# A change to a kernel

A Trainium2 kernel in Tile for eight cores. Each change is traced through the code before it is run; then its result is given, and at the end why.

## The inputs

From the reference program:

~~~python
D_MODEL = 2048
BATCH = 1
SEQ = 512
DEPTH = 1
DEC_BATCH = 1
DEC_SEQ = 1024
PAST_LEN = 128
HEAD_DIM = 64
N_HEADS_A = 16
N_KV_HEADS_A = 4
GROUP_A = N_HEADS_A // N_KV_HEADS_A
WINDOW = 128
BLOCK = 128
N_HEADS_B = 8
D_A = N_HEADS_A * HEAD_DIM
D_KV_A = N_KV_HEADS_A * HEAD_DIM
D_B = N_HEADS_B * 2 * HEAD_DIM
D_MIX = D_A + D_B
SPLIT_WIDTHS = [D_A, D_KV_A, D_KV_A, D_A, D_B, D_B, D_B, D_B]
D_IN_PROJ = sum(SPLIT_WIDTHS)
SPLIT_POINTS = [int(c) for c in np.cumsum(SPLIT_WIDTHS)[:-1]]
NUM_BUCKETS = 32
MAX_DISTANCE = 128
EPS = 1e-6
kernel_name = "hymba_swa_sink_diffattn_t5bias_encoder"
_drawn_inputs = setup_float32
def setup_float32(seed: int = 0) -> dict:
    key = jax.random.key(0)
    ks = jax.random.split(key, 13)
    f32 = jnp.float32
    return {
        "x_prompt": jax.random.normal(ks[0], (BATCH, SEQ, D_MODEL), f32),
        "x_sample": jax.random.normal(ks[1], (DEC_BATCH, DEC_SEQ, D_MODEL), f32),
        "norm_g": 1.0 + 0.05 * jax.random.normal(ks[2], (DEPTH, D_MODEL), f32),
        "w_in": jax.random.normal(ks[3], (DEPTH, D_MODEL, D_IN_PROJ), f32) * D_MODEL ** -0.5,
        "w_out": jax.random.normal(ks[4], (DEPTH, D_MIX, D_MODEL), f32) * D_MIX ** -0.5,
        "sink": 0.5 * jax.random.normal(ks[5], (DEPTH, N_HEADS_A), f32),
        "lambda_q1": 0.1 * jax.random.normal(ks[6], (DEPTH, HEAD_DIM), f32),
        "lambda_k1": 0.1 * jax.random.normal(ks[7], (DEPTH, HEAD_DIM), f32),
        "lambda_q2": 0.1 * jax.random.normal(ks[8], (DEPTH, HEAD_DIM), f32),
        "lambda_k2": 0.1 * jax.random.normal(ks[9], (DEPTH, HEAD_DIM), f32),
        "subln_g": 1.0 + 0.05 * jax.random.normal(ks[10], (DEPTH, 2 * HEAD_DIM), f32),
        "rel_bias": 0.1 * jax.random.normal(ks[11], (NUM_BUCKETS, N_HEADS_A + N_HEADS_B), f32),
        "final_g": 1.0 + 0.05 * jax.random.normal(ks[12], (D_MODEL,), f32),
    }
def setup_float32(seed=0):
    import zlib
    import numpy as np
    out = dict(_drawn_inputs(seed))
    spreads = {}
    factors = {'sink': 8.0, 'lambda_q1': 6.483, 'lambda_k2': 8.0, 'subln_g': 3.083}
    for name, (base, spread) in spreads.items():
        noise = np.random.default_rng([zlib.crc32(name.encode()), seed]).standard_normal(out[name].shape)
        drawn = base * np.exp(spread * noise) if base else spread * noise
        out[name] = __import__('jax').numpy.asarray(drawn.astype(out[name].dtype))
    for name, factor in factors.items():
        out[name] = (out[name] * factor).astype(out[name].dtype)
    return out
def setup_inputs():
    return {k: jnp.asarray(v).astype(jnp.bfloat16) for k, v in setup_float32(0).items()}
~~~

## The kernel

This version passes the check below.

~~~python
import numpy as np
import ml_dtypes
from concourse import bass, mybir
from concourse.libnrt import PhysicalAddress, get_dma_mask_from_physical, logical_to_physical_core_id
BF = mybir.dt.bfloat16
F32 = mybir.dt.float32
ACTF = mybir.ActivationFunctionType
OP = mybir.AluOpType
AX = mybir.AxisListType
GROUPS = [list(range(8))]
D = 2048
EPS = 1e-6
KB_ = 1024
L_MIN, L_MAX = 1e-20, 1e20
B_MIN, B_MAX = 2e-9, 5e8
def input_shard_spec():
    return {}
def _bucket(rel):
    n = abs(rel)
    if n < 8:
        b = n
    else:
        b = 15
        for lo, hi, v in ((8, 12, 8), (12, 16, 9), (16, 23, 10), (23, 32, 11), (32, 46, 12), (46, 64, 13), (64, 91, 14)):
            if lo <= n < hi:
                b = v
    return b + (16 if rel > 0 else 0)
def _consts():
    oh = np.zeros((32, 512), np.float32)
    mask = np.ones((3, 512), np.float32)
    for i in range(511):
        rel = 255 - i
        oh[_bucket(rel), i] = 1.0
        if abs(rel) > 128:
            mask[0:2, i] = 0.0
    ident = np.eye(128, dtype=np.float32)
    anti = ident[::-1].copy()
    pair = (np.arange(128)[:, None] % 32 == np.arange(128)[None, :] % 32).astype(np.float32) / D
    bf = ml_dtypes.bfloat16
    ohr = np.zeros_like(oh)
    ohr[:, :511] = oh[:, 510::-1]
    amask = np.zeros((3, 512), np.float32)
    amask[mask == 0] = -1e30
    amask[:, :511] = amask[:, 510::-1]
    return oh.astype(bf), mask, ident.astype(bf), anti.astype(bf), pair, ohr.astype(bf), amask
def kernel(tc, ins, outs):
    nc = tc.nc
    oh_np, mask_np, ident_np, anti_np, pair_np, ohr_np, amask_np = _consts()
    c_oh = nc.inline_tensor(oh_np, name="c_oh")
    c_mask = nc.inline_tensor(mask_np, name="c_mask")
    c_id = nc.inline_tensor(ident_np, name="c_id")
    c_anti = nc.inline_tensor(anti_np, name="c_anti")
    c_pair = nc.inline_tensor(pair_np, name="c_pair")
    w_in = ins["w_in"][0]
    w_out = ins["w_out"][0]
    xs = ins["x_sample"][0]
    xp = ins["x_prompt"][0]
    c_ohr = nc.inline_tensor(ohr_np, name="c_ohr")
    c_amask = nc.inline_tensor(amask_np, name="c_amask")
    u_dram = nc.dram_tensor("u_scratch", [3, 512], BF)
    u2_dram = nc.dram_tensor("u2_scratch", [3, 512], BF)
    pidS = nc.sync.partition_id()
    pidV = nc.vector.partition_id()
    with (
        tc.sbuf_pool(name="map", bufs=1) as mp,
        tc.sbuf_pool(name="keep", bufs=1) as kp,
        tc.sbuf_pool(name="work", bufs=2) as wk,
        tc.psum_pool(name="psum", bufs=1) as ps,
    ):
        def mtile(shape, dt, name, off):
            return mp.tile(shape, dt, name=name, offset=off)
        xT = [mtile([128, 8, 8, 128], BF, f"xT{b}", b * 16 * KB_) for b in range(3)]
        Wt = mtile([128, 16, 384], BF, "Wt", 48 * KB_)
        Wg = mtile([128, 16, 448], BF, "Wg", 60 * KB_)
        xown = [mtile([128, 2, 1024], BF, f"xown{b}", (112 + 4 * b) * KB_) for b in range(3)]
        mine = [mtile([128, 8, 128], BF, f"mine{b}", (108, 110, 92)[b] * KB_) for b in range(3)]
        kvg = [mtile([128, 8, 4, 64], BF, "kvg0", 100 * KB_), mtile([128, 8, 4, 64], BF, "kvg1", 104 * KB_),
               kp.tile([128, 8, 4, 64], BF, name="kvg2")]
        WO_OFF = [0, 4, 8, 12, 116, 120, 124, 16, 20, 24, 28, 48, 52, 56, 32, 36]
        man = tc.manual_schedule(engines={mybir.EngineType.PE, mybir.EngineType.Pool, mybir.EngineType.DVE, mybir.EngineType.Activation, mybir.EngineType.SP})
        man.__enter__()
        xsrc = [xs[0:512], xs[512:1024], xp]
        par = pidS % 2
        x2_first = []
        def load_x(b):
            rows = bass.ds((pidS // 2) * 128, 128)
            x2_first[:] = [nc.sync.dma_start(out=xown[b][:, 0, :], in_=xsrc[b][rows, bass.ds(par * 1024, 1024)])]
            nc.sync.dma_start(out=xown[b][:, 1, :], in_=xsrc[b][rows, bass.ds((1 - par) * 1024, 1024)])
        load_x(0)
        ident = kp.tile([128, 128], BF, name="ident")
        nc.scalar.dma_start(out=ident[:], in_=c_id[:, :])
        grow = kp.tile([8, 128], BF, name="grow")
        nc.sync.dma_start(out=grow[:], in_=ins["norm_g"][0].rearrange("(k p) -> k p", p=128)[bass.ds(par * 8, 8), :])
        w_k = w_in.rearrange("(k p) c -> p k c", p=128)
        def load_w(kg):
            sl = slice(kg * 4, kg * 4 + 4)
            o = []
            own = lambda c0: bass.ds(pidS * 128 + c0, 128)
            kv = bass.ds((pidS // 2) * 64 + par * 256 + 1024, 64)
            for dst, src in ((Wt[:, sl, 0:128], own(2560)), (Wt[:, sl, 128:256], own(3584)), (Wt[:, sl, 256:384], own(0)),
                             (Wg[:, sl, 0:128], own(1536)), (Wg[:, sl, 128:256], own(4608)), (Wg[:, sl, 256:384], own(5632)),
                             (Wg[:, sl, 384:448], kv)):
                o.append(nc.sync.dma_start(out=dst, in_=w_k[:, sl, src]))
            return o
        load_w(0)
        oh = mtile([32, 512], BF, "oh", 76 * KB_)
        nc.sync.dma_start(out=oh[:], in_=c_oh[:, :])
        mask = mtile([3, 512], F32, "mask", 77 * KB_)
        nc.sync.dma_start(out=mask[:], in_=c_mask[:, :])
        anti = kp.tile([128, 128], BF, name="anti")
        nc.sync.dma_start(out=anti[:], in_=c_anti[:, :])
        rb = kp.tile([32, 3], BF, name="rb")
        nc.sync.dma_start(out=rb[:, 0:2], in_=ins["rel_bias"][:, bass.ds(pidS * 2, 2)])
        nc.sync.dma_start(out=rb[:, 2:3], in_=ins["rel_bias"][:, bass.ds(pidS + 16, 1)])
        w_after = load_w(2)
        load_w(1)
        load_x(1)
        load_w(3)
        bcon = kp.tile([128, 4], BF, name="bcon")
        lam4 = kp.tile([128, 4, 64], BF, name="lam4")
        subr = kp.tile([128, 128], BF, name="subr")
        pair = kp.tile([128, 128], F32, name="pair")
        def small_consts():
            nc.sync.dma_start(out=bcon[:, 0:1], in_=ins["rel_bias"][15:16, bass.ds(pidS + 16, 1)].partition_broadcast(128))
            nc.sync.dma_start(out=bcon[:, 1:2], in_=ins["rel_bias"][31:32, bass.ds(pidS + 16, 1)].partition_broadcast(128))
            nc.sync.dma_start(out=bcon[:, 2:4], in_=ins["sink"][0:1, bass.ds(pidS * 2, 2)].partition_broadcast(128))
            for i, n in enumerate(("lambda_q1", "lambda_k1", "lambda_q2", "lambda_k2")):
                nc.sync.dma_start(out=lam4[:, i, :], in_=ins[n][0:1, :].partition_broadcast(128))
            nc.sync.dma_start(out=subr[:], in_=ins["subln_g"][0:1, :].partition_broadcast(128))
            nc.sync.dma_start(out=pair[:], in_=c_pair[:, :])
        neghalf = kp.tile([128, 1], F32, name="neghalf")
        nc.vector.memset(neghalf[:], -0.5)
        obs = [kp.tile([128, 129], F32, name=f"ob{i}") for i in range(3)]
        for i in range(3):
            nc.vector.memset(obs[i][:, 128:129], (128 * EPS) ** 0.5)
        gT = kp.tile([128, 8], F32, name="gT")
        pg = ps.tile([128, 8], BF, name="pg", tag="tp")
        nc.tensor.transpose(pg[:], grow[:], ident[0:8, 0:8])
        nc.vector.tensor_copy(gT[:], pg[:])
        mas = [kp.tile([128, 8, 2, 32], BF, name=f"ma{u}") for u in range(6)]
        cm1 = tc.collective(replica_groups=GROUPS, shared_outs=[t[:] for t in xT] + [t[:] for t in mas[:3]] + [t[:] for t in kvg], sems=13)
        cc1 = cm1.__enter__()
        def hold(inst, until, why):
            tc.add_manual_dep(inst, until.name, mybir.DependencyInfo(mybir.DependencyClass.Sync, mybir.DependencyReason.DATA), reason=why)
        def prep_stats(b):
            x2 = xown[b]
            junk = mtile([128, 1024], BF, f"junkA{b}", 124 * KB_)
            junk2 = mtile([128, 1024], BF, f"junkB{b}", 126 * KB_)
            ss = wk.tile([128, 2], F32, name=f"ss{b}", tag="ssx")
            nc.scalar.activation(junk[:], x2[:, 1, :], ACTF.Square, scale=D ** -0.5, accum_out=ss[:, 0:1])
            nc.vector.tensor_tensor_reduce(out=junk2[:], in0=x2[:, 0, :], in1=x2[:, 0, :], scale=1.0 / D, scalar=0.0,
                                           op0=OP.mult, op1=OP.add, accum_out=ss[:, 1:2])
            ms = wk.tile([128, 1], F32, name=f"ms{b}", tag="msx")
            nc.vector.tensor_scalar(ms[:], ss[:, 0:1], ss[:, 1:2], EPS, OP.add, OP.add)
            rr = wk.tile([128, 1], F32, name=f"rr{b}", tag="rrx")
            nc.gpsimd.tensor_tensor(rr[:], ms[:], neghalf[:], OP.pow)
            nc.vector.tensor_scalar(x2[:, 0, :], x2[:, 0, :], rr[:], None, OP.mult)
        def prep_tr(b, qs=(0, 1)):
            x2 = xown[b]
            for q in qs:
                pt = ps.tile([128, 4, 128], BF, name=f"pt{b}{q}", tag="st" if b == 0 else "tp", bufs=2 if b == 0 else 1)
                for k in range(4):
                    kk = 4 * q + k
                    nc.tensor.transpose(pt[:, k, :], x2[:, 0, kk * 128:kk * 128 + 128], ident[:])
                st_ = 2 if b == 0 and q == 0 else 4
                for k0 in range(0, 4, st_):
                    kk = 4 * q + k0
                    ev = nc.vector.tensor_tensor(mine[b][:, kk:kk + st_, :], pt[:, k0:k0 + st_, :],
                                                 gT[:, kk:kk + st_].unsqueeze(2).broadcast_to([128, st_, 128]), OP.mult)
                if b == 0 and q == 1:
                    hold(w_after[0].ins, ev.ins, "weights behind the first gather")
                if b > 0:
                    gather(b, ((4 * q, 4 * q + 4, 2 * b + 1 + q),))
        def gather(b, pieces, after=None):
            incs = []
            for lo, hi, q in pieces:
                incs.append(cc1.remote_dma_broadcast_einops(xT[b][:, :, lo:hi, :], mine[b][:, lo:hi, :], remote_sem=cc1.sems[q],
                                                            repeat="R p k f -> S p R k f"))
                if after is not None:
                    hold(cc1.triggers[-1].ins, after.ins, "second half behind the weights")
            for (lo, hi, q), inc in zip(pieces, incs):
                cc1.wait_inc(cc1.sems[q], inc, acquire=[xT[b][:, :, lo:hi, :]])
        prep_stats(0)
        prep_tr(0)
        gather(0, ((0, 2, 0), (2, 4, 1)))
        E = kp.tile([128, 3, 384], BF, name="E")
        Hk = kp.tile([128, 3, 384], BF, name="Hk")
        ok3 = kp.tile([3, 1], F32, name="ok3")
        okp = kp.tile([128, 1], F32, name="okp")
        allok = kp.tile([128, 8, 1], F32, name="allok")
        flag = kp.tile([1, 1], mybir.dt.int32, name="flag")
        lall = kp.tile([128, 12, 4], F32, name="lall")
        ones = kp.tile([128, 1], F32, name="ones")
        def in_range(out, v, lo, hi, nm, a=None):
            p, f = v.shape[0], v.free_size()
            if a is None:
                a = wk.tile([p, f], F32, name=f"ra{nm}", tag=f"ra{nm}", bufs=1)
            nc.vector.tensor_scalar(a[:], v, lo, None, OP.is_ge)
            nc.vector.scalar_tensor_tensor(a[:], v, hi, a[:], OP.is_le, OP.mult)
            nc.vector.tensor_reduce(out, a[:], AX.X, OP.min)
        def u_table():
            pu = ps.tile([3, 512], F32, name="pu", tag="tp")
            nc.tensor.matmul(pu[:], lhsT=rb[:], rhs=oh[:], start=True, stop=True)
            uf = mtile([3, 512], F32, "uf", 79 * KB_)
            nc.scalar.activation(uf[:], pu[:], ACTF.Exp)
            in_range(ok3[:], uf[:], B_MIN, B_MAX, "u", mtile([3, 512], F32, "rau", 82 * KB_))
            ub = mtile([3, 512], BF, "ub", 81 * KB_)
            nc.vector.tensor_tensor(ub[:], uf[:], mask[:], OP.mult)
            nc.gpsimd.dma_start(out=u_dram[:, :], in_=ub[:])
        def hk_load():
            for h in range(3):
                base = u_dram[h:h + 1, 0:384]
                src = bass.AP(tensor=base.tensor, offset=base.offset, ap=[[1, 128], [1, 384]])
                nc.gpsimd.dma_start(out=Hk[:, h, :], in_=src)
        def e_tables():
            for h in range(3):
                pe = ps.tile([128, 384], F32, name=f"pe{h}", tag="tp")
                nc.tensor.matmul(pe[:], lhsT=anti[:], rhs=Hk[:, h, :], start=True, stop=True)
                nc.vector.tensor_copy(E[:, h, :], pe[:])
        SEQ = [(0, 1024), (1024, 512)]
        qA = kp.tile([128, 1536], BF, name="qA")
        qB = kp.tile([128, 1536], BF, name="qB")
        kB = kp.tile([128, 1536], BF, name="kB")
        kA = kp.tile([128, 1536], BF, name="kA")
        vv = kp.tile([128, 12, 194], BF, name="vv")
        g2 = kp.tile([128, 12, 256], BF, name="g2")
        nc.gpsimd.memset(vv[:, :, 64:65], 1.0)
        nc.gpsimd.memset(vv[:, :, 193:194], 1.0)
        SLOT = {"qB": 0, "kB": 128, "qA": 256}
        QK = {"qA": qA, "qB": qB, "kB": kB}
        KORD = [0, 1, 2, 3, 8, 9, 10, 11, 4, 5, 6, 7, 12, 13, 14, 15]
        def mm_T(acc, b, nm, k):
            nc.tensor.matmul(acc, lhsT=Wt[:, k, SLOT[nm]:SLOT[nm] + 128], rhs=xT[b][:, k // 8:8:2, k % 8, :], start=(k == KORD[0]), stop=(k == KORD[-1]))
        def mm_tok(acc, b, i, k, c0=0, c1=448):
            nc.tensor.matmul(acc, lhsT=xT[b][:, 2 * i + k // 8, k % 8, :], rhs=Wg[:, k, c0:c1], start=(k == KORD[0]), stop=(k == KORD[-1]))
        def ev_T(acc, b, nm):
            nc.scalar.copy(QK[nm][:, b * 512:b * 512 + 512], acc)
        def ev_tok(acc, b, i):
            t = b * 4 + i
            th = wk.tile([128, 2, 128], F32, name=f"th{t}", tag="th")
            gsrc = bass.AP(tensor=acc.tensor, offset=acc.offset, ap=[acc.ap[0], [256, 2], [1, 128]])
            nc.scalar.activation(th[:], gsrc, ACTF.Tanh, scale=0.5)
            nc.vector.scalar_tensor_tensor(g2[:, t, :].rearrange("p (s c) -> p s c", s=2), th[:], 1.0, gsrc, OP.add, OP.mult)
            nc.gpsimd.tensor_tensor(g2[:, t, 128:256], g2[:, t, 128:256], sub4[:], OP.mult)
            nc.vector.tensor_copy(vv[:, t, 65:193], acc[:, 128:256])
        def kv_send(b, srcs):
            kvm = wk.tile([128, 4, 64], BF, name=f"kvm{b}", tag="kvm", bufs=2)
            for dst, src in srcs:
                nc.vector.tensor_copy(kvm[:, dst, :], src)
            inc = cc1.remote_dma_broadcast_einops(kvg[b][:], kvm[:], remote_sem=cc1.sems[10 + b], repeat="R p t d -> S p R t d")
            cc1.wait_inc(cc1.sems[10 + b], inc, acquire=[kvg[b][:]])
        KD = {}
        def kv_recv(b):
            sl = (pidV // 2) * 2
            kd = wk.tile([128, 4, 2, 64], BF, name=f"kd{b}", tag="kd", bufs=1)
            nc.vector.tensor_copy(kd[:], kvg[b][:, bass.ds(sl, 1), :, :].rearrange("p r t d -> p (r t) d").unsqueeze(2).broadcast_to([128, 4, 2, 64]))
            nc.vector.tensor_copy(vv[:, 4 * b:4 * b + 4, 0:64], kvg[b][:, bass.ds(sl + 1, 1), :, :].rearrange("p r t d -> p (r t) d"))
            KD[b] = kd
        def tr_k(b):
            kd = KD[b]
            pk = ps.tile([128, 4, 128], BF, name=f"pk{b}", tag="tp")
            for i in range(4):
                nc.tensor.transpose(pk[:, i, :], kd[:, i, :, :].rearrange("p a d -> p (a d)"), ident[:])
            nc.vector.tensor_copy(kA[:, b * 512:b * 512 + 512], pk[:].rearrange("p t c -> p (t c)"))
        PB = {}
        PBOFF = [76, 80, 84, 88, 92, 96, 100, 112]
        def b_scores(s, kb, q0):
            t0, n = SEQ[s]
            nb = n // 128
            if q0 == 0:
                if s == 1:
                    PB[s, kb] = mtile([128, 2, 512], BF, f"PBp{kb}", (104 + 2 * kb) * KB_)
                else:
                    PB[s, kb] = mtile([128, 2, 1024], BF, f"PBs{kb}", PBOFF[kb] * KB_)
            pb = PB[s, kb]
            if True:
                st = ps.tile([128, 2, 512], F32, name=f"stB{s}{kb}{q0}", tag="st", bufs=2)
                for c in range(2):
                    nc.tensor.matmul(st[:, c, :], lhsT=kB[64 * c:64 * c + 64, t0 + kb * 128:t0 + kb * 128 + 128],
                                     rhs=qB[64 * c:64 * c + 64, t0 + q0:t0 + q0 + 512], start=True, stop=True)
                a, z = q0 // 128, q0 // 128 + 4
                segs = [(a, min(z, kb - 1), bconf[:, 1:2]), (max(a, kb - 1), min(z, kb + 2), None), (max(a, kb + 2), z, bconf[:, 0:1])]
                for lo, hi, bias in segs:
                    if lo >= hi:
                        continue
                    o = pb[:, :, lo * 128:hi * 128]
                    i_ = st[:, :, lo * 128 - q0:hi * 128 - q0]
                    if bias is None:
                        nc.scalar.activation(o, i_, ACTF.Exp, scale=0.125)
                        j0 = (lo - kb + 1) * 128
                        w = (hi - lo) * 128
                        nc.vector.tensor_tensor(o, o, E[:, 2:3, j0:j0 + w].broadcast_to([128, 2, w]), OP.mult)
                    else:
                        nc.scalar.activation(o, i_, ACTF.Exp, scale=0.125, bias=bias)
        PA = {}
        def a_scores(s, kb):
            t0, n = SEQ[s]
            nb = n // 128
            lo, hi = max(0, kb - 1), min(nb, kb + 2)
            w = (hi - lo) * 128
            j0 = (lo - kb + 1) * 128
            st = ps.tile([128, 2, 512], F32, name=f"stA{s}{kb}", tag="st", bufs=2)
            for h in range(2):
                nc.tensor.matmul(st[:, h, 0:w], lhsT=kA[64 * h:64 * h + 64, t0 + kb * 128:t0 + kb * 128 + 128],
                                 rhs=qA[64 * h:64 * h + 64, t0 + lo * 128:t0 + hi * 128], start=True, stop=True)
            pa = wk.tile([128, 2, 384], BF, name=f"PA{s}{kb}", tag="PA", bufs=8)
            PA[s, kb] = (pa, lo)
            nc.scalar.activation(pa[:, :, 0:w], st[:, :, 0:w], ACTF.Exp, scale=0.125)
            nc.vector.tensor_tensor(pa[:, :, 0:w], pa[:, :, 0:w], E[:, 0:2, j0:j0 + w], OP.mult)
        def new_mT(u):
            return wk.tile([128, 8, 2, 32], BF, name=f"mT{u}", tag="mT", bufs=3)
        MX = {}
        def pv_block(s, qb, tag="pv"):
            t0, n = SEQ[s]
            nb = n // 128
            t = t0 // 128 + qb
            nbuf = 1 if tag == "pv" else 2
            if tag == "st":
                pv = ps.tile([128, 2, 512], F32, name=f"pv{t}", tag=tag, bufs=2)[:, 0, :]
            else:
                pv = ps.tile([128, 512], F32, name=f"pv{t}", tag=tag, bufs=nbuf)
            kbs = list(range(max(0, qb - 1), min(nb, qb + 2)))
            for h in range(2):
                for kb in kbs:
                    pa, lo = PA[s, kb]
                    j = (qb - lo) * 128
                    nc.tensor.matmul(pv[:, 129 * h:129 * h + 65], lhsT=pa[:, h, j:j + 128], rhs=vv[:, t0 // 128 + kb, 0:65],
                                     start=(kb == kbs[0]), stop=(kb == kbs[-1]))
            for c in range(2):
                for kb in range(nb):
                    nc.tensor.matmul(pv[:, 194 + 129 * c:323 + 129 * c], lhsT=PB[s, kb][:, c, qb * 128:qb * 128 + 128],
                                     rhs=vv[:, t0 // 128 + kb, 65:194], start=(kb == 0), stop=(kb == nb - 1))
            nc.vector.tensor_tensor(lall[:, t, :], pv[:, 64:452:129], es4[:], OP.add)
            pv_tail(t, pv)
        def pv_tail(t, pv):
            rc = wk.tile([128, 4], F32, name=f"rc{t}", tag="rc", bufs=4)
            nc.vector.reciprocal(rc[:], lall[:, t, :])
            nc.vector.tensor_tensor(rc[:], rc[:], mul4[:], OP.mult)
            t1 = wk.tile([128, 128], F32, name=f"t1{t}", tag="t1")
            nc.scalar.activation(t1[:], pv[:, 194:322], ACTF.Copy, scale=rc[:, 2:3])
            ob = obs[t % 3]
            nc.vector.scalar_tensor_tensor(ob[:, 0:128], pv[:, 323:451], rc[:, 3:4], t1[:], OP.mult, OP.add)
            mx = wk.tile([128, 256], BF, name=f"mx{t}", tag="mx")
            for h in range(2):
                nc.vector.scalar_tensor_tensor(mx[:, 64 * h:64 * h + 64], pv[:, 129 * h:129 * h + 64], rc[:, h:h + 1],
                                               g2[:, t, 64 * h:64 * h + 64], OP.mult, OP.mult)
            oj = wk.tile([128, 129], BF, name=f"oj{t}", tag="oj")
            sB = wk.tile([128, 1], F32, name=f"sB{t}", tag="sB", bufs=4)
            nc.scalar.activation(oj[:], ob[:], ACTF.Square, scale=128 ** -0.5, accum_out=sB[:])
            rB = wk.tile([128, 1], F32, name=f"rB{t}", tag="rB", bufs=4)
            nc.gpsimd.tensor_tensor(rB[:], sB[:], neghalf[:], OP.pow)
            MX[t] = (mx, ob, rB)
        def tr_m(t, mT):
            mx, ob, rB = MX[t]
            nc.vector.scalar_tensor_tensor(mx[:, 128:256], ob[:, 0:128], rB[:], g2[:, t, 128:256], OP.mult, OP.mult)
            pm = ps.tile([128, 2, 128], BF, name=f"pm{t}", tag="tp")
            for a in range(2):
                nc.tensor.transpose(pm[:, a, :], mx[:, 128 * a:128 * a + 128], ident[:])
            qi = t % 2
            nc.vector.tensor_copy(mT[:, 4 * qi:4 * qi + 4, :, :].rearrange("p s a t -> p a s t"),
                                  pm[:].rearrange("p a (s t) -> p a s t", s=4))
        def a2a(u, mT):
            cc, sem = (cc1, 7 + u) if u < 3 and not CC2 else (CC2[-1], 6 + u)
            inc = cc.remote_dma_broadcast_einops(mas[u][:], mT[:], remote_sem=cc.sems[sem], rearrange="R p S a t -> S p R a t")
            cc.wait_inc(cc.sems[sem], inc, acquire=[mas[u][:]])
        CC2 = []
        accs = []
        accs.append(ps.tile([128, 512], F32, name="ip0", tag="mm", bufs=2))
        accs.append(ps.tile([128, 512], F32, name="ip1", tag="mm", bufs=2))
        s0 = ps.tile([128, 2, 512], F32, name="ip2", tag="st", bufs=2)
        s1 = ps.tile([128, 2, 512], F32, name="ip3", tag="st", bufs=2)
        a6 = ps.tile([128, 512], F32, name="ip6", tag="pv")
        views = [accs[0][:], accs[1][:], s0[:, 0, :], s0[:, 1, :], s1[:, 0, :], s1[:, 1, :], a6[:]]
        for j, k in enumerate(KORD):
            for i, nm in enumerate(("qB", "kB", "qA")):
                mm_T(views[i], 0, nm, k)
            for i in range(4):
                mm_tok(views[3 + i][:, 0:448], 0, i, k)
            if j == 0:
                u_table()
                gather(0, ((4, 8, 2),), w_after[4])
                hk_load()
            if j == 8:
                prep_stats(1)
            if j == 9:
                prep_tr(1, (0,))
            if j == 10:
                prep_tr(1, (1,))
                small_consts()
                load_x(2)
                hold(x2_first[0].ins, cc1.triggers[-1].ins, "last block behind the second gather")
        fgb = kp.tile([128, 512], BF, name="fgb")
        xres = kp.tile([128, 6, 512], BF, name="xres")
        def out_consts():
            for j in range(4):
                hs = slice(32 * j, 32 * j + 32)
                cs = slice(512 * j, 512 * j + 512)
                nc.sync.dma_start(out=fgb[hs, :], in_=ins["final_g"][cs].unsqueeze(0).partition_broadcast(32))
                nc.sync.dma_start(out=xres[hs, 0:4, :], in_=xs.rearrange("(u t) c -> t u c", u=4)[bass.ds(pidS * 32, 32), :, cs])
                nc.sync.dma_start(out=xres[hs, 4:6, :], in_=xp.rearrange("(u t) c -> t u c", u=2)[bass.ds(pidS * 32, 32), :, cs])
        sub4 = kp.tile([128, 128], BF, name="sub4")
        nc.vector.tensor_scalar(sub4[:], subr[:], 0.4, None, OP.mult)
        for i, nm in enumerate(("qB", "kB", "qA")):
            ev_T(views[i], 0, nm)
        kv_send(0, [(i, views[3 + i][:, 384:448]) for i in range(4)])
        for i in range(4):
            ev_tok(views[3 + i], 0, i)
        out_consts()
        bconf = kp.tile([128, 2], F32, name="bconf")
        nc.vector.tensor_copy(bconf[:], bcon[:, 0:2])
        es4 = kp.tile([128, 4], F32, name="es4")
        nc.vector.memset(es4[:], 0.0)
        nc.scalar.activation(es4[:, 0:2], bcon[:, 2:4], ACTF.Exp)
        lj = kp.tile([128, 64], F32, name="lj")
        ls = kp.tile([128, 2], F32, name="ls")
        for i in range(2):
            nc.vector.tensor_tensor_reduce(out=lj[:], in0=lam4[:, 2 * i, :], in1=lam4[:, 2 * i + 1, :], scale=1.0, scalar=0.0,
                                           op0=OP.mult, op1=OP.add, accum_out=ls[:, i:i + 1])
        nc.scalar.activation(ls[:], ls[:], ACTF.Exp)
        mul4 = kp.tile([128, 4], F32, name="mul4")
        nc.vector.memset(mul4[:, 0:2], 0.5)
        nc.vector.memset(mul4[:, 2:3], 1.0)
        nc.vector.tensor_tensor(mul4[:, 3:4], ls[:, 1:2], ls[:, 0:1], OP.subtract)
        nc.vector.tensor_scalar(mul4[:, 3:4], mul4[:, 3:4], -0.2, None, OP.add)
        w_ok = w_out.rearrange("(k p) c -> p k c", p=128)
        WO = {}
        def load_wo(lo, hi):
            t = mtile([128, hi - lo, 2048], BF, f"wo{lo}", WO_OFF[lo] * KB_)
            nc.sync.dma_start(out=t[:], in_=w_ok[:, lo:hi, :])
            for kc in range(lo, hi):
                WO[kc] = t[:, kc - lo, :]
        KVB = {}
        def groups(b):
            out = []
            def half(box, mk, one, fin, hf):
                def go():
                    if hf == 0:
                        box.append(mk())
                    for k in KORD[8 * hf:8 * hf + 8]:
                        one(box[0][:], k)
                    if hf == 1:
                        fin(box[0][:])
                return go
            for nm in ("kB", "qB", "qA"):
                box = []
                mk = lambda nm=nm: ps.tile([128, 512], F32, name=f"ac{nm}{b}", tag="mm", bufs=2)
                for hf in range(2):
                    out.append(half(box, mk, lambda a, k, nm=nm: mm_T(a, b, nm, k), lambda a, nm=nm: ev_T(a, b, nm), hf))
            for hf in range(2):
                def kv_half(hf=hf, box=KVB.setdefault(b, [])):
                    if hf == 0:
                        box.append(ps.tile([128, 4, 64], F32, name=f"akv{b}", tag="mm", bufs=2))
                    for i in (2 * hf, 2 * hf + 1):
                        for k in KORD:
                            mm_tok(box[0][:, i, :], b, i, k, 384, 448)
                    if hf == 1:
                        kv_send(b, [(slice(0, 4), box[0][:])])
                out.append(kv_half)
            for i in range(4):
                box = []
                mk = lambda i=i: ps.tile([128, 512], F32, name=f"at{b}{i}", tag="mm", bufs=2)
                for hf in range(2):
                    out.append(half(box, mk, lambda a, k, i=i: mm_tok(a[:, 0:384], b, i, k, 0, 384), lambda a, i=i: ev_tok(a, b, i), hf))
            return out
        def run(groups_, fills):
            for i, g in enumerate(groups_):
                g()
                for f in fills.get(i, ()):
                    f()
        B = lambda s, kb, q0=0: (lambda: b_scores(s, kb, q0))
        A = lambda s, kb: (lambda: a_scores(s, kb))
        TK = lambda b: (lambda: tr_k(b))
        KR = lambda b: (lambda: kv_recv(b))
        run(groups(1), {
            1: [e_tables, B(0, 0)],
            2: [B(0, 1)],
            3: [B(0, 2), lambda: prep_stats(2)],
            4: [KR(0), TK(0), B(0, 3)],
            5: [A(0, 0), B(0, 0, 512), lambda: prep_tr(2, (0,))],
            6: [A(0, 1), B(0, 1, 512), lambda: prep_tr(2, (1,))],
            7: [B(0, 2, 512)],
            8: [A(0, 2), B(0, 3, 512)],
            9: [B(0, 4)],
            10: [B(0, 4, 512), lambda: load_wo(0, 2)],
            11: [KR(1), TK(1), B(0, 5), A(0, 3), lambda: load_wo(2, 4)],
            12: [B(0, 5, 512), A(0, 4), lambda: load_wo(4, 7)],
            13: [B(0, 6), A(0, 5)],
            14: [B(0, 6, 512), B(0, 7)],
            15: [B(0, 7, 512), A(0, 6)],
        })
        mTs = [new_mT(u) for u in range(6)]
        PV = lambda s, qb, tag="pv": (lambda: pv_block(s, qb, tag))
        TM = lambda t, mT: (lambda: tr_m(t, mT))
        def SEND(b, mT):
            return lambda: a2a(b, mT)
        run(groups(2), {
            0: [PV(0, 0), lambda: load_wo(7, 9)],
            1: [A(0, 7), lambda: load_wo(9, 11)],
            2: [TM(0, mTs[0]), PV(0, 1)],
            4: [TM(1, mTs[0]), SEND(0, mTs[0]), PV(0, 2)],
            5: [PV(0, 3), lambda: load_wo(11, 14)],
            6: [TM(2, mTs[1]), B(1, 0)],
            7: [PV(0, 4), TM(3, mTs[1]), SEND(1, mTs[1])],
            8: [B(1, 1)],
            9: [TM(4, mTs[2]), PV(0, 5), KR(2)],
            10: [B(1, 2), TK(2)],
            11: [TM(5, mTs[2]), SEND(2, mTs[2]), PV(0, 6)],
            12: [B(1, 3), A(1, 0)],
            13: [PV(0, 7), A(1, 1)],
            14: [TM(6, mTs[3]), A(1, 2)],
            15: [A(1, 3)],
        })
        load_wo(14, 15)
        load_wo(15, 16)
        man.__exit__(None, None, None)
        YOFF = [40, 60, 68, 76, 84, 92]
        YA = [mtile([128, 8, 512], BF, f"yall{u}", YOFF[u] * KB_) for u in range(6)]
        PY = {}
        def op_part(u, lo, hi):
            if lo == 0:
                PY[u] = ps.tile([128, 512], F32, name=f"py{u}", tag="mm", bufs=2)
            py, ma = PY[u], mas[u]
            for kc in range(lo, hi):
                a, r = kc // 8, kc % 8
                for j in range(4):
                    nc.tensor.matmul(py[32 * j:32 * j + 32, :], lhsT=ma[:, r, a, :], rhs=WO[kc][:, j * 512:j * 512 + 512],
                                     start=(kc == 0), stop=(kc == 15), tile_position=(0, 32 * j))
        FIN = {}
        def op_fin(u):
            py = PY[u]
            z = wk.tile([128, 512], F32, name=f"z{u}", tag="z")
            zj = wk.tile([128, 512], BF, name=f"zj{u}", tag="zj")
            zs = wk.tile([128, 1], F32, name=f"zs{u}", tag="zs")
            nc.vector.tensor_tensor(z[:], py[:], xres[:, u, :], OP.add)
            nc.scalar.activation(zj[:], z[:], ACTF.Square, accum_out=zs[:])
            FIN[u] = (z, zs)
        ZR = {}
        def op_out(u):
            z, zs = FIN[u]
            pz = ps.tile([128, 1], F32, name=f"pz{u}", tag="tp")
            nc.tensor.matmul(pz[:], lhsT=pair[:], rhs=zs[:], start=True, stop=True)
            zr = wk.tile([128, 1], F32, name=f"zr{u}", tag="zr")
            zm = wk.tile([128, 1], F32, name=f"zm{u}", tag="zm")
            nc.vector.tensor_scalar(zm[:], pz[:], EPS, None, OP.add)
            nc.gpsimd.tensor_tensor(zr[:], zm[:], neghalf[:], OP.pow)
            ZR[u] = zr
        def op_send(u):
            z, zr = FIN[u][0], ZR[u]
            y = wk.tile([128, 512], BF, name=f"y{u}", tag="y")
            nc.vector.scalar_tensor_tensor(y[:], z[:], zr[:], fgb[:], OP.mult, OP.mult)
            yall = YA[u]
            cc = CC2[-1]
            o = outs[1][0][u * 256:u * 256 + 256] if u < 4 else outs[0][0][(u - 4) * 256:(u - 4) * 256 + 256]
            if True:
                for arm in tc.SwitchCoreId([mybir.EngineType.Pool, mybir.EngineType.SP], n=256):
                    rank = arm.logical % 8
                    node = arm.node_id_4 & 1
                    first = arm.logical % 128 - rank
                    phys = [logical_to_physical_core_id(first + r, node, trn_type="TRN2") for r in range(8)]
                    to = PhysicalAddress.from_phys(phys[0])
                    cc.remote_dma(yall[:, rank, :], y[:], remote_sem=cc.sems[u], pid=to.pnc, routing_id=to.rid,
                                  dma_engine_mask=get_dma_mask_from_physical(phys[rank], phys[0]))
                    if rank == 0:
                        total = sum(bin(get_dma_mask_from_physical(p, phys[0])).count("1") for p in phys)
                        cc.wait_inc(cc.sems[u], total, acquire=[yall[:]])
                        for j in range(4):
                            nc.sync.dma_start(out=o.rearrange("(r t) c -> t r c", t=32)[:, :, j * 512:j * 512 + 512], in_=yall[32 * j:32 * j + 32, :, :])
        cm1.__exit__(None, None, None)
        cm2 = tc.collective(replica_groups=GROUPS, shared_outs=[t[:] for t in YA] + [t[:] for t in mas[3:]] + [allok[:]], sems=13)
        CC2.append(cm2.__enter__())
        man = tc.manual_schedule(engines={mybir.EngineType.PE, mybir.EngineType.Pool, mybir.EngineType.DVE, mybir.EngineType.Activation, mybir.EngineType.SP})
        man.__enter__()
        OP_ = lambda u, lo: (lambda: op_part(u, lo, lo + 2))
        FI = lambda u: (lambda: op_fin(u))
        OU = lambda u: (lambda: op_out(u))
        OS = lambda u: (lambda: op_send(u))
        def check_local():
            nc.vector.memset(ones[:], 1.0)
            in_range(okp[:], lall[:].rearrange("p t m -> p (t m)"), L_MIN, L_MAX, "l")
            nc.vector.tensor_tensor(okp[0:3, :], okp[0:3, :], ok3[:], OP.mult)
            inc = CC2[0].remote_dma_broadcast_einops(allok[:], okp[:], remote_sem=CC2[0].sems[12], repeat="R p f -> S p R f")
            CC2[0].wait_inc(CC2[0].sems[12], inc, acquire=[allok[:]])
        def check_all():
            oks = wk.tile([128, 1], F32, name="oks", tag="oks", bufs=1)
            nc.vector.tensor_reduce(oks[:], allok[:].rearrange("p r f -> p (r f)"), AX.X, OP.add)
            pf = ps.tile([1, 1], F32, name="pf", tag="tp")
            nc.tensor.matmul(pf[:], lhsT=oks[:], rhs=ones[:], start=True, stop=True)
            nc.vector.tensor_scalar(flag[:], pf[:], 1023.5, None, OP.is_lt)
        run([OP_(u, lo) for u in range(6) for lo in range(0, 16, 2)], {
            0: [TM(7, mTs[3]), SEND(3, mTs[3])],
            3: [PV(1, 0)],
            6: [PV(1, 1, "st")],
            8: [FI(0)],
            10: [TM(8, mTs[4]), PV(1, 2)],
            12: [OU(0)],
            13: [TM(9, mTs[4]), SEND(4, mTs[4]), PV(1, 3, "st")],
            15: [OS(0)],
            16: [FI(1)],
            17: [TM(10, mTs[5])],
            19: [OU(1)],
            20: [TM(11, mTs[5]), SEND(5, mTs[5])],
            22: [OS(1)],
            23: [check_local],
            33: [check_all],
            24: [FI(2)],
            27: [OU(2)],
            30: [OS(2)],
            32: [FI(3)],
            35: [OU(3)],
            38: [OS(3)],
            40: [FI(4)],
            43: [OU(4)],
            46: [OS(4)],
            47: [FI(5), OU(5), OS(5)],
        })
        man.__exit__(None, None, None)
        cm2.__exit__(None, None, None)
        unsafe = nc.values_load(flag[0:1, 0:1], min_val=0, max_val=1)
        with tc.If(unsafe != 0):
            ohr = mtile([32, 512], BF, "ohr", 100 * KB_)
            nc.sync.dma_start(out=ohr[:], in_=c_ohr[:, :])
            amask = mtile([3, 512], F32, "amask", 101 * KB_)
            nc.sync.dma_start(out=amask[:], in_=c_amask[:, :])
            pu = ps.tile([3, 512], F32, name="pu2", tag="tp")
            nc.tensor.matmul(pu[:], lhsT=rb[:], rhs=ohr[:], start=True, stop=True)
            ub = mtile([3, 512], BF, "ub2", 103 * KB_)
            nc.vector.tensor_tensor(ub[:], pu[:], amask[:], OP.add)
            nc.sync.dma_start(out=u2_dram[:, :], in_=ub[:])
            Hk2 = mtile([128, 3, 384], BF, "Hk2", 104 * KB_)
            Fb = mtile([128, 3, 384], F32, "Fb", 108 * KB_)
            for h in range(3):
                base = u2_dram[h:h + 1, 0:384]
                nc.sync.dma_start(out=Hk2[:, h, :], in_=bass.AP(tensor=base.tensor, offset=base.offset, ap=[[1, 128], [1, 384]]))
            for h in range(3):
                pe = ps.tile([128, 384], F32, name=f"pf{h}", tag="tp")
                nc.tensor.matmul(pe[:], lhsT=anti[:], rhs=Hk2[:, h, :], start=True, stop=True)
                nc.vector.tensor_copy(Fb[:, h, :], pe[:])
            sinkf = mtile([128, 2], F32, "sinkf", 113 * KB_)
            nc.vector.tensor_copy(sinkf[:], bcon[:, 2:4])
            sc = mtile([128, 1024], F32, "sc", 100 * KB_)
            pp = mtile([128, 1024], BF, "pp", 104 * KB_)
            ppT = mtile([128, 8, 128], BF, "ppT", 106 * KB_)
            def safe_block(s, qb):
                t0, n = SEQ[s]
                nb, t = n // 128, t0 // 128 + qb
                qs = slice(t0 + qb * 128, t0 + qb * 128 + 128)
                pv = ps.tile([128, 512], F32, name=f"spv{t}", tag="pv")
                for m in range(4):
                    is_a, i = m < 2, m % 2
                    rows = slice(64 * i, 64 * i + 64)
                    st = ps.tile([128, 2, 512], F32, name=f"sst{t}{m}", tag="st", bufs=2)
                    stf = st[:].rearrange("p a f -> p (a f)")
                    a, z = max(0, qb - 1), min(nb, qb + 2)
                    lo, hi = (a, z) if is_a else (0, nb)
                    q_, k_ = (qA, kA) if is_a else (qB, kB)
                    for f0 in range(lo * 128, hi * 128, 512):
                        f1 = min(f0 + 512, hi * 128)
                        nc.tensor.matmul(stf[:, f0 - lo * 128:f1 - lo * 128], lhsT=q_[rows, qs], rhs=k_[rows, t0 + f0:t0 + f1], start=True, stop=True)
                    w = (hi - lo) * 128
                    cs = lambda x, y: slice((x - lo) * 128, (y - lo) * 128)
                    nc.vector.scalar_tensor_tensor(sc[:, cs(a, z)], stf[:, cs(a, z)], 0.125,
                                                   Fb[:, i if is_a else 2, (a - qb + 1) * 128:(z - qb + 1) * 128], OP.mult, OP.add)
                    for x, y, col in ((lo, a, 0), (z, hi, 1)):
                        if x < y:
                            nc.vector.tensor_scalar(sc[:, cs(x, y)], stf[:, cs(x, y)], 0.125, bconf[:, col:col + 1], OP.mult, OP.add)
                    mx_ = wk.tile([128, 2], F32, name=f"smx{t}{m}", tag="smx")
                    nc.vector.tensor_reduce(mx_[:, 0:1], sc[:, 0:w], AX.X, OP.max)
                    if is_a:
                        nc.vector.tensor_tensor(mx_[:, 0:1], mx_[:, 0:1], sinkf[:, i:i + 1], OP.max)
                    nc.vector.tensor_scalar(mx_[:, 0:1], mx_[:, 0:1], -1.0, None, OP.mult)
                    nc.scalar.activation(pp[:, 0:w], sc[:, 0:w], ACTF.Exp, bias=mx_[:, 0:1], accum_out=lall[:, t, m:m + 1])
                    if is_a:
                        nc.scalar.activation(mx_[:, 1:2], sinkf[:, i:i + 1], ACTF.Exp, bias=mx_[:, 0:1])
                        nc.vector.tensor_tensor(lall[:, t, m:m + 1], lall[:, t, m:m + 1], mx_[:, 1:2], OP.add)
                    for kb in range(lo, hi):
                        pt = ps.tile([128, 128], BF, name=f"spt{t}{m}{kb}", tag="tp")
                        nc.tensor.transpose(pt[:], pp[:, cs(kb, kb + 1)], ident[:])
                        nc.vector.tensor_copy(ppT[:, kb - lo, :], pt[:])
                    vs = slice(0, 65) if is_a else slice(65, 194)
                    off = 129 * i + (0 if is_a else 194)
                    for kb in range(lo, hi):
                        nc.tensor.matmul(pv[:, off:off + vs.stop - vs.start], lhsT=ppT[:, kb - lo, :], rhs=vv[:, t0 // 128 + kb, vs],
                                         start=(kb == lo), stop=(kb == hi - 1))
                pv_tail(t, pv)
            cm3 = tc.collective(replica_groups=GROUPS, shared_outs=[x[:] for x in YA] + [x[:] for x in mas], sems=12)
            CC2.append(cm3.__enter__())
            for u in range(6):
                mT = new_mT(10 + u)
                for qi in range(2):
                    t = 2 * u + qi
                    safe_block(0 if t < 8 else 1, t % 8)
                    tr_m(t, mT)
                a2a(u, mT)
            for u in range(6):
                op_part(u, 0, 16)
                op_fin(u)
                op_out(u)
                op_send(u)
            cm3.__exit__(None, None, None)
~~~

## The check

Each version is built for the chip and then run in the instruction-level simulator with its race detector on. The run must end, and the outputs must be finite and agree with the reference within bounds. A version can fail by a data race, a semaphore race, a deadlock, NaN or inf, wrong values, a read of memory that it has not written, or a refusal by the build. The simulator fills memory that was never written with NaN and refuses most reads of bytes that still belong to an earlier tile. Tile gives a tile its slot at its first write; tiles of one tag take their slots in the order in which the code first writes them, while other ready work may be reordered; a deadlock over slots is found when the kernel is built.

## Change 1, to the kernel above

~~~diff
--- before.py
+++ after.py
@@ -237,7 +237,7 @@
             nc.scalar.copy(QK[nm][:, b * 512:b * 512 + 512], acc)
         def ev_tok(acc, b, i):
             t = b * 4 + i
-            th = wk.tile([128, 2, 128], F32, name=f"th{t}", tag="th")
+            th = wk.tile([128, 2, 128], F32, name=f"th{t}", tag="th", bufs=2)
             gsrc = bass.AP(tensor=acc.tensor, offset=acc.offset, ap=[acc.ap[0], [256, 2], [1, 128]])
             nc.scalar.activation(th[:], gsrc, ACTF.Tanh, scale=0.5)
             nc.vector.scalar_tensor_tensor(g2[:, t, :].rearrange("p (s c) -> p s c", s=2), th[:], 1.0, gsrc, OP.add, OP.mult)
@@ -380,6 +380,8 @@
                 u_table()
                 gather(0, ((4, 8, 2),), w_after[4])
                 hk_load()
+            if j == 12:
+                e_tables()
             if j == 8:
                 prep_stats(1)
             if j == 9:
@@ -432,68 +434,105 @@
         KVB = {}
         def groups(b):
             out = []
-            def half(box, mk, one, fin, hf):
+            def quarter(box, mk, one, fin, q):
                 def go():
-                    if hf == 0:
+                    if q == 0:
                         box.append(mk())
-                    for k in KORD[8 * hf:8 * hf + 8]:
+                    for k in KORD[4 * q:4 * q + 4]:
                         one(box[0][:], k)
-                    if hf == 1:
+                    if q == 3:
                         fin(box[0][:])
                 return go
+            for i in range(4):
+                def kv_quarter(i=i, box=KVB.setdefault(b, [])):
+                    if i == 0:
+                        box.append(ps.tile([128, 4, 64], F32, name=f"akv{b}", tag="mm", bufs=2))
+                    for k in KORD:
+                        mm_tok(box[0][:, i, :], b, i, k, 384, 448)
+                    if i == 3:
+                        kv_send(b, [(slice(0, 4), box[0][:])])
+                out.append((0.53, 0.0, kv_quarter))
             for nm in ("kB", "qB", "qA"):
                 box = []
                 mk = lambda nm=nm: ps.tile([128, 512], F32, name=f"ac{nm}{b}", tag="mm", bufs=2)
-                for hf in range(2):
-                    out.append(half(box, mk, lambda a, k, nm=nm: mm_T(a, b, nm, k), lambda a, nm=nm: ev_T(a, b, nm), hf))
-            for hf in range(2):
-                def kv_half(hf=hf, box=KVB.setdefault(b, [])):
-                    if hf == 0:
-                        box.append(ps.tile([128, 4, 64], F32, name=f"akv{b}", tag="mm", bufs=2))
-                    for i in (2 * hf, 2 * hf + 1):
-                        for k in KORD:
-                            mm_tok(box[0][:, i, :], b, i, k, 384, 448)
-                    if hf == 1:
-                        kv_send(b, [(slice(0, 4), box[0][:])])
-                out.append(kv_half)
+                for q in range(4):
+                    out.append((1.05, 0.48 * (q == 3), quarter(box, mk, lambda a, k, nm=nm: mm_T(a, b, nm, k), lambda a, nm=nm: ev_T(a, b, nm), q)))
             for i in range(4):
                 box = []
                 mk = lambda i=i: ps.tile([128, 512], F32, name=f"at{b}{i}", tag="mm", bufs=2)
-                for hf in range(2):
-                    out.append(half(box, mk, lambda a, k, i=i: mm_tok(a[:, 0:384], b, i, k, 0, 384), lambda a, i=i: ev_tok(a, b, i), hf))
+                for q in range(4):
+                    out.append((0.79, 0.27 * (q == 3), quarter(box, mk, lambda a, k, i=i: mm_tok(a[:, 0:384], b, i, k, 0, 384), lambda a, i=i: ev_tok(a, b, i), q)))
             return out
         def run(groups_, fills):
             for i, g in enumerate(groups_):
                 g()
                 for f in fills.get(i, ()):
                     f()
+        def plan(groups_, units, events, t_act):
+            t, free, todo = 0.0, [t_act, t_act], list(units)
+            done = {}
+            def more(limit):
+                nonlocal t, t_act
+                while todo:
+                    ready = [u for u in todo if u[0] in done and done[u[0]] + u[1] <= t]
+                    if not ready or min(free) > limit:
+                        return
+                    u = ready[0]
+                    todo.remove(u)
+                    u[4]()
+                    b = free.index(min(free))
+                    t = max(t, free[b]) + u[2]
+                    t_act = max(t_act, t + 0.25) + u[3]
+                    free[b] = t_act + 0.25
+            done[None] = 0.0
+            for i, (pe, act, g) in enumerate(groups_):
+                g()
+                t += pe
+                if act:
+                    t_act = max(t_act, t + 0.25) + act
+                done[i] = t + 1.0
+                for name, f in events.get(i, ()):
+                    f()
+                    done[name] = t + 1.0
+                more(t)
+            while todo:
+                assert min(free) < 1e6
+                t = max(t, min(free))
+                for u in todo:
+                    assert u[0] in done, u[:2]
+                t = max(t, min(done[u[0]] + u[1] for u in todo))
+                more(max(t, min(free)))
         B = lambda s, kb, q0=0: (lambda: b_scores(s, kb, q0))
         A = lambda s, kb: (lambda: a_scores(s, kb))
         TK = lambda b: (lambda: tr_k(b))
         KR = lambda b: (lambda: kv_recv(b))
-        run(groups(1), {
-            1: [e_tables, B(0, 0)],
-            2: [B(0, 1)],
-            3: [B(0, 2), lambda: prep_stats(2)],
-            4: [KR(0), TK(0), B(0, 3)],
-            5: [A(0, 0), B(0, 0, 512), lambda: prep_tr(2, (0,))],
-            6: [A(0, 1), B(0, 1, 512), lambda: prep_tr(2, (1,))],
-            7: [B(0, 2, 512)],
-            8: [A(0, 2), B(0, 3, 512)],
-            9: [B(0, 4)],
-            10: [B(0, 4, 512), lambda: load_wo(0, 2)],
-            11: [KR(1), TK(1), B(0, 5), A(0, 3), lambda: load_wo(2, 4)],
-            12: [B(0, 5, 512), A(0, 4), lambda: load_wo(4, 7)],
-            13: [B(0, 6), A(0, 5)],
-            14: [B(0, 6, 512), B(0, 7)],
-            15: [B(0, 7, 512), A(0, 6)],
-        })
+        half = lambda gs: [lambda a=gs[i], b=gs[i + 1]: (a[2](), b[2]()) for i in range(0, len(gs), 2)]
+        ucost = lambda s, kb, q0: 0.95 + 0.2 * ((q0 // 128 < kb - 1) + (q0 // 128 + 4 > kb + 2))
+        bu = lambda kb, q0, dep: (dep, 0.0, 0.53, ucost(0, kb, q0), B(0, kb, q0))
+        au = lambda kb, dep: (dep, 0.0, 0.4, 0.8, A(0, kb))
+        units = [bu(kb, 0, None) for kb in range(4)] + [bu(4, 0, 7)] + [au(kb, "k0") for kb in range(3)]
+        units += [bu(0, 512, 11), bu(1, 512, 11), bu(5, 0, 7), bu(2, 512, 11), bu(3, 512, 11), bu(6, 0, 7), au(3, "k1"), bu(7, 0, 7)]
+        units += [bu(4, 512, 11), au(4, "k1"), bu(5, 512, 11), au(5, "k1"), bu(6, 512, 11), au(6, "k1"), bu(7, 512, 11)]
+        W_ = lambda lo, hi: ("w", lambda: load_wo(lo, hi))
+        plan(groups(1), units, {
+            8: [("r", KR(0))],
+            9: [("k0", TK(0))],
+            10: [("p", lambda: prep_stats(2))],
+            13: [("p", lambda: prep_tr(2, (0,)))],
+            14: [("p", lambda: prep_tr(2, (1,)))],
+            16: [("r", KR(1))],
+            17: [("k1", TK(1))],
+            18: [W_(0, 2)],
+            22: [W_(2, 4)],
+            26: [W_(4, 7)],
+        }, 2.5)
+        man.__exit__(None, None, None)
         mTs = [new_mT(u) for u in range(6)]
         PV = lambda s, qb, tag="pv": (lambda: pv_block(s, qb, tag))
         TM = lambda t, mT: (lambda: tr_m(t, mT))
         def SEND(b, mT):
             return lambda: a2a(b, mT)
-        run(groups(2), {
+        run(half(groups(2)), {
             0: [PV(0, 0), lambda: load_wo(7, 9)],
             1: [A(0, 7), lambda: load_wo(9, 11)],
             2: [TM(0, mTs[0]), PV(0, 1)],
@@ -512,7 +551,6 @@
         })
         load_wo(14, 15)
         load_wo(15, 16)
-        man.__exit__(None, None, None)
         YOFF = [40, 60, 68, 76, 84, 92]
         YA = [mtile([128, 8, 512], BF, f"yall{u}", YOFF[u] * KB_) for u in range(6)]
         PY = {}
~~~

### Trace

1. The diff, hunk by hunk.
 - `ev_tok`: tag `th` gets an explicit `bufs=2`.
 - Block-0 loop: `e_tables()` is now called at `j == 12`; it touches PSUM tag `tp`, `Hk`, `anti` and `E`.
 - `groups`: quarters replace halves, the kv group comes first, and entries become tuples `(pe, act, fn)`. Tag `mm`, `kvg[b]`, sems 10+b.
 - `plan`: a new emitter that places score units by a time estimate. It reaches `PB`, `PA`, `st`, `kA`, `qA`, `qB`, `kB`.
 - Block-1 events: `KR`, `TK`, `prep_stats(2)`, `prep_tr(2)` and `load_wo` move to new indices. They touch `mine[2]`, `xown[2]`, `xT[2]` and `wo` tiles.
 - `man.__exit__` moves up to just after `plan`; block 2 runs `half(groups(2))` with old fill indices.

2. Tag `th`. The pool is `tc.sbuf_pool(name="work", bufs=2)`, so the explicit 2 equals the default. Nothing moves.

3. `e_tables` at `j == 12`. Are `Hk` and a `tp` slot available? `u_table` and `hk_load` are emitted at `j == 0`, so `Hk` has its writer first. `tp` has one slot; `pu`, `ptb` tiles of block 1 and then `pe0..2` are first written in that order, and each is read by an earlier DVE or ScalarE instruction. The Pool DMA behind `hk_load` waits only for `u_dram` and for the held second gather, which waits for a weight DMA. None of these waits for PE at `j >= 12`. E is written before the first `b_scores`. Closed.

4. `groups(1)` indices. Four kv quarters are 0..3, kB is 4..7, qB 8..11, qA 12..15, token groups 16..31. Dependency 7 is the end of kB, 11 the end of qB. `au(3..6)` depend on `k1`, event 17, after qA's end at 15. `box=KVB.setdefault(b, [])` yields the same list for all four quarters, and `i == 0` appends before use. `kd` has one slot: `TK(0)` at 9 reads kd0 before `KR(1)` at 16 writes kd1. Operand readiness is in order.

5. `PB` creation: `if q0 == 0` creates the tile. Could a `512` unit precede it? `B(5,0)` depends on 7 and stands earlier in the list than `B(5,512)`, which depends on 11; since `more` takes `ready[0]`, the creator comes first, for each kb. No KeyError.

6. Fixed offsets. `PBOFF = [76, 80, 84, 88, 92, 96, 100, 112]`, each tile `[128, 2, 1024]` BF, 4 KiB per partition. PBs4 is thus 92..96 KiB. `mine` offsets are `(108, 110, 92)`, `[128, 8, 128]` BF being 2 KiB, so `mine[2]` is 92..94 KiB. The two overlap. In the earlier schedule `prep_tr(2)` stood at 5 and 6 and `B(0, 4)` at 9, so mine2 was filled and sent before PBs4 was first written. Which comes first now? `prep_tr(2)` is at events 13 and 14; `B(0,4)` must be located by running `plan`.

7. `plan` by hand, `t_act = 2.5`, `free = [2.5, 2.5]`.
 - Groups 0..3 add 0.53 each: t = 2.12; no unit, since min(free) 2.5 exceeds t.
 - Group 4: t = 3.17. B(0,0) is emitted: t = 3.70, t_act = 3.95 + 1.15 = 5.10, free[0] = 5.35. B(0,1): t = 4.23, t_act = 6.25, free[1] = 6.50. Limit 3.17 stops it.
 - Group 5: t = 5.28 < 5.35, none.
 - Group 6: t = 6.33. B(0,2): t = 6.86, t_act = 8.26, free[0] = 8.51.
 - Group 7: t = 7.91, t_act = 8.74, done[7] = 8.91. B(0,3): t = 8.44, t_act = 9.89, free[1] = 10.14.
 - Group 8: t = 9.49, `KR(0)` emitted. min(free) = 8.51 is within the limit, done[7] = 8.91 <= 9.49, so the first ready unit is `bu(4, 0, 7)`: B(0,4) is emitted here.
 So PBs4 is first written at group 8, five groups before mine2's first write.

8. Consequence under Tile's slot rule. PBs4 takes 92..96 KiB at its first write. Its release follows all its accessors, and these include the `pv_block(0, qb)` matmuls, `lhsT=PB[s, kb][...]` with kb = 4, emitted in block 2. The DVE write `mine[b][:, kk:kk + st_, :]` at event 13 must wait for that release. Can PV run without that DVE write? B(0,4,512) depends on 11, and the DVE multiply of its middle segment (`max(4, 3)` to `min(8, 6)`, blocks 4 and 5) is needed by PV. Is that unit emitted before event 13? In the list it stands after A(0..2), B(0), B(1), B(5,0), B(2), B(3), B(6,0), A(3), B(7,0). A(3) needs `k1` at 17, yet a ready later unit can overtake it; even so, ten units (A three, B seven) lie before it and could not all pass between groups 9 and 12 at two slots in flight, each about 0.8 to 1.15 of `t_act`. It is therefore emitted after event 13.

9. The cycle. Inside the manual schedule DVE keeps the written order: mine2's evacuation, then the later E multiplies for PBs4's second half. The Trainium skill on PSUM says the VectorE queue is strict FIFO. Evacuation waits for release of PBs4; release waits for PV; PV waits for the E multiply, which is queued on DVE behind the evacuation. Moving `man.__exit__` does not open it, as both DVE instructions lie within the manual part.

10. Does the other assignment help, with PBs4 waiting for mine2 because mine2's `mtile` call stands earlier? Then B(0,4,0) waits for mine2's write and send. Its kb = 4, q0 = 0 segment `max(0, 3)`..`min(4, 6)` has a DVE multiply ahead of the evacuation on the same queue, so that blocks as well. Both directions close a loop.

11. Remaining places. PBs6 (100..104) overlays kvg0, whose reader `KR(0)` is emitted at group 8 before B(0,6). `load_wo(4, 7)` at 116..128 stands at event 26, after mine2's preparation read xown2. In block 2, qA is entries 6 and 7, yet `load_wo(11, 14)` (48..60 KiB, all of Wt) remains at entry 5. Its DMA waits for Wt's last matmul, and no matmul of block 2 reads those rows of WO, so it only comes late. B(1,0) at 6 follows qB's end at 5; A(1,0) at 12 follows qA and `TK(2)`. These hold.

12. Weighing. The Wt overlay is harmless by ordering. The PBs4 and mine2 overlay inverts a needed order on a fixed address, with both DVE writes held in program order; it is certain on every schedule, and no value is produced before it. The forecast is a deadlock over the 92 KiB bytes, found when the kernel is built.

Verdict before the run: it deadlocks (chance of passing: 4 in 100).

### Result

The version deadlocked.

~~~text
concourse.bass_interp.DeadlockException: Deadlock detected!
Tile wo7_950 (needed by I-951, InstDMACopy from kernel.py::431) is waiting for a slot of tag 'offset=16384 bytes=8192 bufs=1 align_bytes=32' of pool 'map' (bufs=1); live tiles on the bytes of that tag's free slots: xT1_111.
Tile wo9_994 (needed by I-995, InstDMACopy from kernel.py::431) is waiting for a slot of tag 'offset=24576 bytes=8192 bufs=1 align_bytes=32' of pool 'map' (bufs=1); live tiles on the bytes of that tag's free slots: xT1_111.
Tile wo11_1158 (needed by I-1159, InstDMACopy from kernel.py::431) is waiting for a slot of tag 'offset=49152 bytes=12288 bufs=1 align_bytes=32' of pool 'map' (bufs=1); all of that tag's slots are held by Wt_113.
Tile wo14_1506 (needed by I-1507, InstDMACopy from kernel.py::431) is waiting for a slot of tag 'offset=32768 bytes=4096 bufs=1 align_bytes=32' of pool 'map' (bufs=1); live tiles on the bytes of that tag's free slots: xT2_112.
Tile wo15_1508 (needed by I-1509, InstDMACopy from kernel.py::431) is waiting for a slot of tag 'offset=36864 bytes=4096 bufs=1 align_bytes=32' of pool 'map' (bufs=1); live tiles on the bytes of that tag's free slots: xT2_112.
Tile wo4_835 (needed by I-836, InstDMACopy from kernel.py::431) is waiting for a slot of tag 'offset=118784 bytes=12288 bufs=1 align_bytes=32' of pool 'map' (bufs=1); live tiles on the bytes of that tag's free slots: xown2_117.
Tile mine2_120 (needed by I-675, InstTensorTensor from kernel.py::168) is waiting for a slot of tag 'offset=94208 bytes=2048 bufs=1 align_bytes=32' of pool 'map' (bufs=1); live tiles on the bytes of that tag's free slots: PBs4_602.
Tile pt21_686 (needed by I-687, InstMatmult from kernel.py::164) is waiting for a slot of tag 'tp' of pool 'psum' (bufs=1); all of that tag's slots are held by pt20_670.
Tile pv1_1010 (needed by I-1011, InstMatmult from kernel.py::327) is waiting for a slot of tag 'pv' of pool 'psum' (bufs=1); all of that tag's slots are held by pv0_914.
[cut]
~~~

## Trying a fix

Steps 6 to 9 already find it: `mine2_120`, needed by I-675 at offset 94208 (92 KiB), waits for the live `PBs4_602`. A repair must emit both B(0, 4) units after the last `prep_tr(2)` event. In the same way wo11 at offset 49152 precedes Wt's last readers, now entries 6 and 7, so it moves to 7.

~~~diff
--- before.py
+++ after.py
@@ -511,7 +511,7 @@
         bu = lambda kb, q0, dep: (dep, 0.0, 0.53, ucost(0, kb, q0), B(0, kb, q0))
         au = lambda kb, dep: (dep, 0.0, 0.4, 0.8, A(0, kb))
-        units = [bu(kb, 0, None) for kb in range(4)] + [bu(4, 0, 7)] + [au(kb, "k0") for kb in range(3)]
+        units = [bu(kb, 0, None) for kb in range(4)] + [bu(4, 0, "m2")] + [au(kb, "k0") for kb in range(3)]
         units += [bu(0, 512, 11), bu(1, 512, 11), bu(5, 0, 7), bu(2, 512, 11), bu(3, 512, 11), bu(6, 0, 7), au(3, "k1"), bu(7, 0, 7)]
-        units += [bu(4, 512, 11), au(4, "k1"), bu(5, 512, 11), au(5, "k1"), bu(6, 512, 11), au(6, "k1"), bu(7, 512, 11)]
+        units += [bu(4, 512, "m2"), au(4, "k1"), bu(5, 512, 11), au(5, "k1"), bu(6, 512, 11), au(6, "k1"), bu(7, 512, 11)]
         W_ = lambda lo, hi: ("w", lambda: load_wo(lo, hi))
         plan(groups(1), units, {
@@ -520,5 +520,5 @@
             10: [("p", lambda: prep_stats(2))],
             13: [("p", lambda: prep_tr(2, (0,)))],
-            14: [("p", lambda: prep_tr(2, (1,)))],
+            14: [("m2", lambda: prep_tr(2, (1,)))],
             16: [("r", KR(1))],
             17: [("k1", TK(1))],
@@ -538,7 +538,7 @@
             2: [TM(0, mTs[0]), PV(0, 1)],
             4: [TM(1, mTs[0]), SEND(0, mTs[0]), PV(0, 2)],
-            5: [PV(0, 3), lambda: load_wo(11, 14)],
+            5: [PV(0, 3)],
             6: [TM(2, mTs[1]), B(1, 0)],
-            7: [PV(0, 4), TM(3, mTs[1]), SEND(1, mTs[1])],
+            7: [PV(0, 4), TM(3, mTs[1]), SEND(1, mTs[1]), lambda: load_wo(11, 14)],
             8: [B(1, 1)],
             9: [TM(4, mTs[2]), PV(0, 5), KR(2)],
~~~

mine2 is written and sent before PBs4's first write, and the unit that creates PBs4 still stands before its second half. Events 7 and 11 precede 14, so operands stay ready. B(0, 6) cannot become ready before group 8, after KR(0) has read kvg0. No bytes are added. The remaining risk is block 2, now scheduled outside the manual part, which the first deadlock kept from finishing; its written order looks feasible. Chance of passing: 77 in 100.

The patched version passed the check.

The run confirms the forecast for the check; the patched version was not run on a chip. Tying both B(0, 4) units to `m2` cures the fault and gives up the early place of `B(0, 4)` at group 8. "A repair must" is too strong: giving the two tiles bytes that do not overlap would also remove this wait. "In the same way" overstates the wo11 case: nothing shows that a reader of `Wt` waits for that load, and step 11 has it only come late. Moving it was not tested alone.

## Why change 1 failed

By the rule given with the check, a tile takes its slot at its first write, so of two tiles on the same bytes the one written first must be releasable before the other's first write. Here PBs4's release needs a DVE multiply that `manual_schedule` keeps behind the evacuation into `mine[2]`. Before the change, `prep_tr(2)` stood at fills 5 and 6 and `B(0, 4)` at 9, so `mine[2]` took and left the bytes first.

On a chip. The build stops while the instructions are being ordered, so no program exists and nothing reaches a chip.

The trace in hindsight. The first forecast, of a deadlock, was right. Step 7 decided it, and its arithmetic recounts exactly: t = 9.49 at group 8 with `bu(4, 0, 7)` first among the ready units. Step 8's bound is loose, but its order holds.

Step 10's alternative assignment is settled by the message: PBs4 is the live tile. Steps 6 to 9 hold and match the pair named. Step 11 already judged the Wt overlay harmless; the patched version moves that load as well, so its run does not test that judgement.

To carry over. When a change reorders work under a manual schedule, recompute for every pair of tiles at overlapping fixed offsets which is first written first, and check that its release does not depend on an instruction queued behind the other's first write.
